# A change to a kernel

A Trainium2 kernel in raw Bass. Each change is traced through the code before it is run; then its result is given, and at the end why.

## The inputs

From the reference program:

~~~python
D_MODEL = 2048
BATCH = 1
SEQ = 256
DEPTH = 1
DEC_BATCH = 8
DEC_SEQ = 4
PAST_LEN = 256
PAGE_SIZE = 128
MIX_W = D_MODEL
HG_W = MIX_W // 2
SB_W = MIX_W - HG_W
HG_DK = 128
HG_HEADS = HG_W // HG_DK
HG_DV = HG_W // HG_HEADS
SB_DH = 128
SB_HEADS = SB_W // SB_DH
IN_W = 4 * HG_W + 3 * SB_W
HG_CHUNK = 64
SB_QBLOCK = 128
SB_SCALE = 1.0 / math.sqrt(SB_DH)
SB_BIAS_INIT = -6.0
N_GROUPS = 4
EXPERTS_PER_GROUP = 8
N_EXPERTS = N_GROUPS * EXPERTS_PER_GROUP
TOP_K = 2
EXPERT_FF = D_MODEL // 4
ALPHA = (2.0 * DEPTH) ** 0.25
BETA = (8.0 * DEPTH) ** -0.25
LN_EPS = 1e-5
RMS_EPS = 1e-6
kernel_name = 'hymba_hgrn2_stickbreak_hmoe_step'
~~~

The reference program's inputs, by name, type and shape:

~~~text
x_prompt: float32 [1, 256, 2048]
x_sample: float32 [8, 4, 2048]
cache_k: float32 [1, 20, 128, 8, 128]
cache_v: float32 [1, 20, 128, 8, 128]
state_hgrn: float32 [1, 8, 8, 128, 128]
page_table: int32 [8, 2]
c_prompt: float32 [1, 2048]
c_sample: float32 [8, 2048]
hg_lb_logits: float32 [2, 1024]
w_ada: float32 [1, 2048, 12288]
b_ada: float32 [1, 12288]
w_in: float32 [1, 2048, 7168]
hg_norm: float32 [1, 128]
sb_norm: float32 [1, 128]
sb_bias: float32 [1, 8]
w_o: float32 [1, 2048, 2048]
ln1_g: float32 [1, 2048]
ln1_b: float32 [1, 2048]
w_gr: float32 [1, 2048, 4]
b_gr: float32 [1, 4]
w_er: float32 [1, 2048, 4, 8]
b_er: float32 [1, 4, 8]
w_gate: float32 [1, 32, 2048, 512]
w_up: float32 [1, 32, 2048, 512]
w_down: float32 [1, 32, 512, 2048]
ln2_g: float32 [1, 2048]
ln2_b: float32 [1, 2048]
~~~

## The kernel

This version passes the check below. Parts that the changes do not touch are left out, as marked.

~~~python
from contextlib import ExitStack
import concourse.bass as bass
from concourse import mybir
F32 = mybir.dt.float32
I32 = mybir.dt.int32
U32 = mybir.dt.uint32
ACT = mybir.ActivationFunctionType
ALU = mybir.AluOpType
AX = mybir.AxisListType.X
P = 128
D = 2048
KC = D // P
TP, NSEQ, SS = 256, 8, 4
TS = NSEQ * SS
T = TP + TS
H = 8
R = 1 + NSEQ
PAST, PAGE = 256, 128
NPG = PAST // PAGE
# ... lines 20 to 23 left out
NG, NEG, NE, FF = 4, 8, 32, 512
NL = NG + NE
B = 64
NBLK = NE + (2 * T) // B - 1
CH = 32
SLOTS = 8
MOE_CHUNKS = 12
TILES = [(0, 128), (128, 128), (256, 32)]
# ... lines 32 to 38 stand in the diff
        def sem(name):
            return ctx.enter_context(nc.semaphore(name))
        ps = ctx.enter_context(nc.psum_tensor("ps", [P, 8, 512], F32))
        ring = sb("ring", [P, SLOTS, D])
        ident = sb("ident", [P, P])
        tri = sb("tri", [P, P])
        ones = sb("ones", [P, P])
# ... lines 46 to 48 left out
        strict4 = sb("strict4", [TS, TS])
# ... lines 50 to 64 left out
        epsr = sb("epsr", [P, 2])
# ... lines 66 to 69 left out
        arena = sb("arena", [P, ARENA])
        def area(at, *shape, parts=P):
            n = 1
            for s in shape:
                n *= s
            assert at + n <= ARENA, (at, shape)
            v = arena[0:parts, at:at + n]
            if len(shape) == 1:
                return v
            names = "abcde"[:len(shape)]
            return v.rearrange(f"p ({' '.join(names)}) -> p {' '.join(names)}",
                               **{k: s for k, s in zip(names, shape)})
# ... lines 82 to 122 left out
        qpad = area(TOK + 2048, 4, NSEQ, TS)
# ... lines 124 to 127 left out
        r2 = [area(13824 + T * i, T) for i in range(4)]
        mu = area(14976, T)
        rstd = area(15264, T)
        lt1 = area(15552, T)
# ... lines 132 to 138 stand in the diff
        xg = area(8192, D, parts=B)
        xgT = area(10240, KC, B)
        hid = area(11264, 256)
        hsil = area(11520, 256)
        hT = area(11776, 2, P)
# ... lines 144 to 162 stand in the diff
        u_ready, evac_act, evac_dve = sem("u_ready"), sem("evac_act"), sem("evac_dve")
        kout_pe, kout_evac = sem("kout_pe"), sem("kout_evac")
        (z_pe, z_dve, soft_act, sp_ready, c_pe, d_dve, a_ready, o_pe, o_evac) = (sem(n) for n in (
            "z_pe", "z_dve", "soft_act", "sp_ready", "c_pe", "d_dve", "a_ready", "o_pe", "o_evac"))
        kT_pe, kT_act, kT_dve, zr_pe, zr_dve, zt_pe, zt_dve = (
            sem(n) for n in ("kT_pe", "kT_act", "kT_dve", "zr_pe", "zr_dve", "zt_pe", "zt_dve"))
        ss_pe, ss_dve, ss_act = sem("ss_pe"), sem("ss_dve"), sem("ss_act")
        hg_pe, hg_dve, hg_act, vblk_ready, lb_dve, lb_act = (
            sem(n) for n in ("hg_pe", "hg_dve", "hg_act", "vblk_ready", "lb_dve", "lb_act"))
        kd_pe, kd_act, u_pe, u_dve = sem("kd_pe"), sem("kd_act"), sem("u_pe"), sem("u_dve")
        us_pe, us_dve, os_pe = sem("us_pe"), sem("us_dve"), sem("os_pe")
        qpad_ready, osr_dve, osr_pe, osm_dve = (sem(n) for n in ("qpad_ready", "osr_dve", "osr_pe", "osm_dve"))
        hgo_pe, hgo_act = sem("hgo_pe"), sem("hgo_act")
        nsq_act, nm_pe, nrs_act, nm_dve = sem("nsq_act"), sem("nm_pe"), sem("nrs_act"), sem("nm_dve")
        xa_ready, wo_dve, wo_act, st_pe = sem("xa_ready"), sem("wo_dve"), sem("wo_act"), sem("st_pe")
        ln_dve, rstd_act, x1_act, u2_dve = sem("ln_dve"), sem("rstd_act"), sem("x1_act"), sem("u2_dve")
        rt_pe, rt_dve, rt_act, tt_pe, tt_act = (sem(n) for n in ("rt_pe", "rt_dve", "rt_act", "tt_pe", "tt_act"))
        plan_ready, idx_ready = sem("plan_ready"), sem("idx_ready")
# ... lines 181 to 189 stand in the diff
        vm = rta(108, 3)
        gmax = rta(111, 3)
        gone = rta(114, 3, NG)
# ... lines 193 to 214 left out
        onesNE = rta(962, NE)
        rsel = [rta(994 + 192 * k, 3, B) for k in range(2)]
        NB1 = NBLK + 1
        bsel = [rta(1378 + 123 * k, 3, NB1) for k in range(2)]
        eid = rta(1624, NB1, parts=1)
        ecmp = area(13824, NB1, NE, parts=1)
        gate2 = sb("gate2", [P, 2, 3])
# ... lines 222 to 232 stand in the diff
        block = ctx.enter_context(nc.Block())
        def bc(ap, at, n):
            v = ap.unsqueeze(at)
            return v.to_broadcast([*v.shape[:at], n, *v.shape[at + 1:]])
        N_MIX, N_SQ, N_SV, N_V, N_WO = 2 * KC, 2 * KC + 96, 2 * KC + 112, 2 * KC + 128, 2 * KC + 136
        MIX = 3 * SLOTS
        def used(n):
            return SLOTS + n + 1
# ... lines 241 to 245 left out
        def _(sp):
            def put(n_wait, slot, src):
                sp.wait_ge(ring_used, n_wait)
                sp.dma_start(ring[:, slot, :], src).then_inc(slot_loaded[slot], 16)
            sp.dma_start(cin[:], cT.rearrange("p m r -> p (m r)")).then_inc(c_loaded, 16)
            sp.dma_start(pages[:], page_table[:]).then_inc(pages_loaded, 16)
# ... lines 252 to 265 left out
            sp.wait_ge(pages_loaded, 16)
            def put_pages(n, b, cache):
                sp.wait_ge(ring_used, n + 1)
                for pg in range(NPG):
                    i = b * NPG + pg
                    page = sp.value_load(pages[0:1, i:i + 1], min_val=0, max_val=NPHYS - 1)
                    sp.dma_start(ring[:, n % SLOTS, pg * 1024:(pg + 1) * 1024],
                                 cache[bass.ds(page, 1)].rearrange("g p n -> p (g n)")
# ... lines 274 to 276 left out
                put_pages(N_SV + 2 * c + 1, c, cache_k)
            for b in range(NSEQ):
                put_pages(N_V + b, b, cache_v)
# ... lines 280 to 303 stand in the diff
            sp.wait_ge(ssample_stored, H * 16)
            sp.wait_ge(u2_stored, 3 * 16)
            sp.wait_ge(out_stored, 3 * 16)
        @block.gpsimd
        def _(pool):
            count = [0]
            def link(ins):
                count[0] += 1
                ins.then_inc(pool_step, 1)
                pool.wait_ge(pool_step, count[0])
# ... lines 314 to 320 left out
            pool.dma_start(biasb[:], sb_bias.partition_broadcast(P)).then_inc(small_loaded, 16)
            pool.dma_start(ln1t[:], ln1[:]).then_inc(small_loaded, 16)
            pool.dma_start(wr[:], w_r[:]).then_inc(small_loaded, 16)
            pool.dma_start(br[:], b_r.partition_broadcast(P)).then_inc(small_loaded, 16)
            for j in range(4):
                pool.dma_start(bg2[32 * j:32 * j + 32, :], b_g2[j].partition_broadcast(32)).then_inc(small_loaded, 16)
# ... lines 327 to 363 left out
            pool.sem_inc(consts_ready, 1)
# ... lines 365 to 368 left out
            for h in range(H):
                if h >= 1:
                    pool.wait_ge(us_pe, 2 * h)
                nc.gpsimd.tensor_tensor(vblk, bc(tok[0:TS, 5, h * P:(h + 1) * P], 1, NSEQ),
                                        bc(seqmask[:], 2, P), ALU.mult).then_inc(vblk_ready, 1)
                pool.wait_ge(us_dve, 3 * (h + 1))
                pool.dma_start(s_s[:, h].rearrange("b p v -> p b v"), s0[h % 2]).then_inc(ssample_stored, 16)
                if h + 2 < H:
                    pool.wait_ge(ssample_stored, 16 * (h + 1))
                    pool.dma_start(s0[h % 2], state[:, h + 2].rearrange("b p v -> p b v")
                                   ).then_inc(s0_loaded[h % 2], 16)
                if h % 4 == 3:
                    pool.wait_ge(u_dve, 8 * (h // 4 + 1))
                    pool.dma_start(s_p[h - 3:h + 1].rearrange("h p v -> p h v"), shist[:, 7, :, :]
                                   ).then_inc(sprompt_stored, 16)
            for i, (t0, tn) in enumerate(TILES):
                pool.wait_ge(kout_evac, i + 1)
                dst = k_p[t0:t0 + tn, :] if i < 2 else k_s[:]
                pool.dma_start(dst, kstage[0:tn, i, :]).then_inc(k_stored, 16)
            pool.wait_ge(evac_act, 24)
            pool.wait_ge(evac_dve, 24)
            for i, (t0, tn) in enumerate(TILES):
                dst = v_p[t0:t0 + tn, :] if i < 2 else v_s[:]
                pool.dma_start(dst, tok[0:tn, i, :]).then_inc(v_stored, 16)
# ... lines 393 to 404 stand in the diff
            pool.wait_ge(plan_ready, 2)
            nblocks = pool.value_load(plan[0:1, NB1:NB1 + 1], min_val=0, max_val=NBLK)
            pool.wait_ge(u2_stored, 3 * 16)
            def gather(n):
                pool.wait_ge(idx_ready, n)
                pool.sem_inc(wait_carrier, 1)
                nc.gpsimd.indirect_dma_start(out=xg, out_offset=None, in_=u2_rows[:],
                                             in_offset=bass.IndirectOffsetOnAxis(idx1[:, 0:1], 0)
                                             ).then_inc(gathered, 16)
# ... lines 414 to 435 stand in the diff
            def ada_chunk(slot, is_loaded, t, freed):
                pe.wait_ge(slot_loaded[slot], is_loaded)
                if t == 0 and freed is not None:
                    pe.wait_ge(rows_copied, freed)
                for j in range(4):
                    last = mm(ps[32 * j:32 * j + 32, 0, :], silu_c[:, t, :], ring[:, slot, 512 * j:512 * (j + 1)],
                              start=(t == 0), stop=(t == KC - 1))
                last.then_inc(ring_used, 1)
# ... lines 444 to 450 left out
            def head_chunk(slot, bank):
# ... lines 452 to 454 left out
                last.then_inc(ring_used, 1)
            def row_chunk(slot, c):
# ... lines 457 to 461 left out
                last.then_inc(ring_used, 1)
            pe.sem_inc(ring_used, SLOTS)
            pe.sem_inc(hT_pe, 1)
# ... lines 465 to 508 left out
            for half in range(2):
# ... lines 510 to 525 left out
                for c in range(8):
# ... lines 527 to 536 left out
                    for h in range(4):
                        k = heads[h]
                        last = mm(ps[:, 2, P * h:P * (h + 1)], kdt[r0:r0 + CH, tt, h, :],
                                  tok[r0:r0 + CH, 3 + tt, P * k:P * (k + 1)], start=True, stop=True,
                                  tile_position=(r0, 0))
# ... lines 542 to 560 left out
                for pair in range(2):
                    if pair == 1:
                        pe.wait_ge(osr_dve, half + 1)
                        nc.tensor.transpose(ps[:, 3, P:2 * P], osr, ident[:]).then_inc(osr_pe, 1)
# ... lines 565 to 629 left out
            for h in range(H + 2):
# ... lines 631 to 675 left out
                if h == 5:
                    pe.wait_ge(ss_act, 2)
                    for b in range(NSEQ):
# ... lines 679 to 685 left out
                        last.then_inc(ring_used, 1)
# ... lines 687 to 696 left out
            for k in range(2 * H):
# ... lines 698 to 700 left out
                mm(ps[:, 2 + k % 2, 0:T], ones[:], sqo[k % 2], start=True, stop=True).then_inc(nm_pe, 1)
# ... lines 702 to 705 left out
            def sums(m):
                pe.wait_ge(wo_act, m + 1)
                mm(ps[:, 2, 0:T], ones[:], rT[:, m, :], start=(m == 0), stop=(m == KC - 1))
                mm(ps[:, 3, 0:T], ones[:], r2[m % 4], start=(m == 0), stop=(m == KC - 1)).then_inc(st_pe, 1)
            for m in range(KC):
# ... lines 711 to 717 left out
                last.then_inc(ring_used, 1)
# ... lines 719 to 722 left out
            pe.sem_inc(moe_used, SLOTS)
# ... lines 724 to 728 left out
            def turn_tokens(n, src):
                i, q = n // 4 % 3, n % 4
                t0, tn = TILES[i]
                if n >= 2:
                    pe.wait_ge(tt_act, n - 1)
# ... lines 734 to 743 left out
            pe.wait_ge(rt_dve, 1)
# ... lines 745 to 753 left out
            pe.wait_ge(rt_dve, 2)
# ... lines 755 to 759 left out
            pe.wait_ge(tt_act, 24)
            pe.sem_inc(moe_used, MOE_CHUNKS - SLOTS)
            pe.wait_ge(ss_dve, 5)
            pe.wait_ge(plan_ready, 2)
            nblocks = pe.value_load(plan[0:1, NB1:NB1 + 1], min_val=0, max_val=NBLK)
            def turn_rows(n):
                pe.wait_ge(gathered, n * 16)
                pe.sem_inc(wait_carrier, 1)
                for m in range(KC):
                    last = nc.tensor.transpose(ps[:, m // 8, B * (m % 8):B * (m % 8 + 1)], xg[:, P * m:P * (m + 1)],
# ... lines 770 to 775 stand in the diff
                r = slice(32 * j, 32 * j + 32)
                mm(ps[:, 2, :], rowsel[r, 0:P], ada_rows[r, :], start=True, stop=True, tile_position=(32 * j, 0))
                mm(ps[0:TS, 3, :], rowsel[r, P:P + TS], ada_rows[r, :], start=True, stop=True,
                   tile_position=(32 * j, 0)).then_inc(g2_pe, 1)
            pe.wait_ge(g2_act, 4)
            with pe.Fori(0, NBLK) as i:
                with pe.If(i < nblocks):
                    pe.wait_ge(x_copied, i + 1)
                    for c in range(8):
                        pe.wait_ge(moe_loaded[c], i * 16 + 16)
                        for t in range(4):
                            for s in range(2):
                                last = mm(ps[B * s:B * (s + 1), 2 + c // 4, 0:256], xgT[:, 4 * (c % 4) + t, :],
                                          ring[:, c, 512 * t + 256 * s:512 * t + 256 * (s + 1)],
                                          start=(c % 4 == 0 and t == 0), stop=(c % 4 == 3 and t == 3))
# ... lines 791 to 801 stand in the diff
                            for s in range(2):
                                last = mm(ps[B * s:B * (s + 1), 5 + nn, :], hT[:, q % 2, B * (q // 2):B * (q // 2 + 1)],
# ... lines 804 to 809 stand in the diff
            count = [0]
            def link(ins):
                count[0] += 1
# ... lines 813 to 819 stand in the diff
                for c in range(0, SLOTS, 2):
                    act.wait_ge(ring_used, g * MIX + used(N_MIX + 3 * c + 2))
                    nc.scalar.copy(hf_hq[:, bass.ds(g * H + c, 1), :].rearrange("p a t -> p (a t)"),
                                   ps[:, 4 + c % 4, 0:T]).then_inc(evac_act, 1)
            def evacuate_head(dst, n, bank):
                act.wait_ge(ring_used, used(n))
                nc.scalar.copy(dst, ps[:, bank, 0:T]).then_inc(evac_act, 1)
            def evacuate_rows(n, slot):
                act.wait_ge(ring_used, used(n))
                for i, (t0, tn) in enumerate(TILES):
# ... lines 830 to 832 left out
            A(lbt[:, 2, :], lbt[:, 2, :], ACT.Exp).then_inc(lb_act, 1)
# ... lines 834 to 836 left out
            A(t1, hf, ACT.Exp, scale=-1.0).then_inc(hg_act, 1)
# ... lines 838 to 840 left out
            A(t1, t1, ACT.Ln).then_inc(hg_act, 1)
# ... lines 842 to 844 left out
            A(khat, t1, ACT.Exp, scale=-1.0).then_inc(hg_act, 1)
# ... lines 846 to 850 left out
            A(dec[:, :, 8:16], bs[:, :, :, SS - 1], ACT.Exp).then_inc(hg_act, 1)
            evacuate_head(hg[:, 4, :], N_G + 3 * 4, 4)
            act.wait_ge(hg_dve, 4)
            A(t1, t1, ACT.Exp).then_inc(hg_act, 1)
# ... lines 855 to 858 left out
            A(t1, hg, ACT.Exp, scale=-1.0).then_inc(hg_act, 1)
            evacuate_rows(N_MIX + 3 * MIX + 3 * 3 + 2, 3)
            for half in range(2):
# ... lines 862 to 868 left out
                nc.scalar.copy(kdts, ps[0:TS, 7, :].rearrange("p (h s) -> p h s", s=P)).then_inc(kd_act, 1)
# ... lines 870 to 876 left out
            act.wait_ge(sprompt_stored, 2 * 16)
            for c in range(SLOTS):
                if c == 3:
                    act.wait_ge(ssample_stored, H * 16)
# ... lines 881 to 888 left out
            for h in range(H + 1):
                if h < H:
# ... lines 891 to 896 left out
                    A(e, e, ACT.Ln, bias=1.0).then_inc(soft_act, 1)
                if h >= 1:
# ... lines 899 to 902 left out
                    A(aa[k % 2], zn[k % 2], ACT.Exp).then_inc(a_ready, 1)
                if h == 1:
# ... lines 905 to 910 left out
                    A(eN, eN, ACT.Ln, bias=1.0).then_inc(ss_act, 1)
                if h == 4:
# ... lines 913 to 916 left out
                    A(aN, dN, ACT.Exp).then_inc(ss_act, 1)
# ... lines 918 to 922 left out
            for k in range(2 * H + 1):
                if k < 2 * H:
                    if k >= 2:
                        act.wait_ge(nm_pe, k - 1)
                    A(sqo[k % 2], (hout if k < H else mixT)[:, k, :], ACT.Square).then_inc(nsq_act, 1)
                if k >= 1:
# ... lines 929 to 933 left out
                    A(rst[j % 2], rst[j % 2], ACT.Exp, scale=-0.5).then_inc(nrs_act, 1)
            for m in range(KC):
# ... lines 936 to 938 left out
                A(r2[m % 4], rT[:, m, :], ACT.Square).then_inc(wo_act, 1)
            act.wait_ge(ln_dve, 1)
            link(A(lt1, lt1, ACT.Ln, bias=epsr[:, 1:2]))
            A(rstd, lt1, ACT.Exp, scale=-0.5).then_inc(rstd_act, 1)
            for m in range(KC):
                act.wait_ge(ln_dve, 2 + m // 4)
                A(rT[:, m, :], rT[:, m, :], ACT.Identity, bias=ln1t[:, 1, m:m + 1], scale=ln1t[:, 0, m:m + 1]
# ... lines 946 to 948 left out
            nc.scalar.copy(lgT[:], ps[0:NL, 4, 0:T]).then_inc(rt_act, 1)
            for n in range(12):
                t0, tn = TILES[n // 4]
# ... lines 952 to 964 stand in the diff
                  ps[0:tn, 6 + n % 2, :].rearrange("t (m p) -> t m p", m=4), ACT.Copy, scale=ALPHA
                  ).then_inc(tt_act, 1)
            act.wait_ge(plan_ready, 2)
            nblocks = act.value_load(plan[0:1, NB1:NB1 + 1], min_val=0, max_val=NBLK)
# ... lines 969 to 975 stand in the diff
                nc.scalar.copy(g2p[:, 512 * j:512 * (j + 1)], ps[:, 2, :])
                nc.scalar.copy(g2s[0:TS, 512 * j:512 * (j + 1)], ps[0:TS, 3, :]).then_inc(g2_act, 1)
            with act.Fori(0, NBLK) as i:
                with act.If(i < nblocks):
                    act.wait_ge(moe_used, i * MOE_CHUNKS + (MOE_CHUNKS + 4))
                    act.wait_ge(hid_dve, i + 1)
# ... lines 982 to 1002 stand in the diff
            count = [0]
            def link(ins):
                count[0] += 1
                ins.then_inc(dve_step, 1)
# ... lines 1007 to 1013 stand in the diff
            link(v.reciprocal(ctmp[:], ctmp[:]))
            v.tensor_tensor(silu_c[:, :, 0:R], cin[:].rearrange("p (m r) -> p m r", r=R),
                            ctmp[:].rearrange("p (m r) -> p m r", r=R), ALU.mult).then_inc(silu_c_ready, 1)
# ... lines 1017 to 1019 left out
            v.tensor_tensor(lbt[:, 2, :], lbt[:, 1, :], lbt[:, 0, :], ALU.subtract).then_inc(lb_dve, 1)
            def copy_rows_out(n_used, turned, bias=None):
                dve.wait_ge(ring_used, n_used)
# ... lines 1023 to 1026 left out
                else:
                    v.tensor_tensor(ada_rows[:], ps[:, 0, :], bias, ALU.add).then_inc(rows_copied, 1)
            def add_bias(six):
                dve.wait_ge(rows_turned, six + 1)
                for c in range(4):
                    src = ps[:, 1, P * c:P * (c + 1)].rearrange("p (j r) -> p j r", j=4)[:, :, 0:R]
                    dst = adaT[:, bass.ds(six, 1)].rearrange("p a (j c) r -> p c (a j) r", j=4)[:, c]
                    bias = badaT[:, bass.ds(six, 1), :].rearrange("p a (j c) -> p c (a j)", j=4)[:, c]
# ... lines 1035 to 1051 left out
            with dve.Fori(0, 2) as g:
                for c in range(1, SLOTS, 2):
                    if c == 7:
                        copy_rows_out(g * MIX + used(N_MIX + 22), g + 2)
                    dve.wait_ge(ring_used, g * MIX + used(N_MIX + 3 * c + 2))
# ... lines 1057 to 1059 left out
            def evacuate_head(dst, n, bank):
                dve.wait_ge(ring_used, used(n))
                v.tensor_copy(dst, ps[:, bank, 0:T]).then_inc(evac_dve, 1)
            def evacuate_rows(n, slot):
                dve.wait_ge(ring_used, used(n))
# ... lines 1065 to 1191 left out
            for c in range(SLOTS + 1):
# ... lines 1193 to 1204 left out
                if c >= 1:
                    dve.wait_ge(zt_pe, c)
                    src = ps[:, 7, :].rearrange("p (g h t) -> p g h t", g=NPG, h=H)
                    v.tensor_copy(zP4[:, :, c - 1], src[:, :, :, SS * (c - 1):SS * c]).then_inc(zt_dve, 1)
            dve.wait_ge(hgo_pe, 4)
            for h in range(H + 2):
# ... lines 1211 to 1232 left out
                if h == 1:
                    dve.wait_ge(zt_dve, NSEQ)
                    dve.wait_ge(k_stored, 3 * 16)
                    bias = bc(bc(biasb[:], 1, NPG * NSEQ), 3, SS)
# ... lines 1237 to 1242 left out
                    v.tensor_tensor(zN, zN, bc(biasb[0:TS, :], 2, TS), ALU.add).then_inc(ss_dve, 1)
                if h == 2:
# ... lines 1245 to 1248 left out
                    v.tensor_tensor(sN, sN, bc(strict4[:], 1, H), ALU.mult).then_inc(ss_dve, 1)
                if h == 4:
# ... lines 1251 to 1254 left out
                    v.tensor_tensor(dN.rearrange("p h t -> p (h t)"), zN.rearrange("p h t -> p (h t)"),
                                    ps[0:TS, 0, 0:TS * H], ALU.subtract).then_inc(ss_dve, 1)
# ... lines 1257 to 1263 left out
            for k in range(2 * H):
                dve.wait_ge(nrs_act, k + 1)
                w = normw[:, k // H:k // H + 1]
                src = (hout if k < H else mixT)[:, k, :]
# ... lines 1268 to 1273 left out
            for m in range(KC):
                dve.wait_ge(ring_used, used(N_WO + m))
# ... lines 1276 to 1291 left out
            for q in range(4):
                part = rT[:, 4 * q:4 * q + 4, :]
                v.tensor_tensor(part, part, bc(rstd, 1, 4), ALU.mult).then_inc(ln_dve, 1)
# ... lines 1295 to 1336 left out
            v.tensor_tensor(both, oh[0], oh[1], ALU.add).then_inc(rt_dve, 1)
# ... lines 1338 to 1348 left out
            v.tensor_copy(plan[0:1, NB1:NB1 + 1], cum[0:1, NE - 1:NE]).then_inc(plan_ready, 1)
            link(v.tensor_copy(rank, ps[:, 2, 0:3 * NE].rearrange("p (i e) -> p i e", e=NE)))
            v.memset(gslot[:], 0.0)
            for k in range(2):
# ... lines 1353 to 1358 left out
                link(v.tensor_tensor(tmp32, oh[k], bc(base, 1, 3), ALU.mult))
                link(v.tensor_reduce(blk, tmp32, AX, ALU.add))
                link(v.tensor_tensor(blk, blk, blkr, ALU.add))
                link(v.scalar_tensor_tensor(gslot[:, k, :], blk, float(B), sl, ALU.mult, ALU.add))
                if k == 0:
                    link(v.tensor_tensor(tokid[:], tokid[:], vm, ALU.mult))
                for i in range(3):
                    v.tensor_scalar(rsel[k][:, i, :], iotab[:], sl[:, i:i + 1], None, ALU.is_equal)
                    last = v.tensor_scalar(bsel[k][:, i, :], iotab[:, 0:NB1], blk[:, i:i + 1], tokid[:, i:i + 1],
                                           ALU.is_equal, ALU.mult)
# ... lines 1369 to 1375 stand in the diff
            link(v.tensor_reduce(gw, gexp, AX, ALU.add))
            link(v.tensor_scalar(tmp3, m2, 1.0, None, ALU.add))
# ... lines 1378 to 1384 stand in the diff
                    dve.wait_ge(sil_act, i + 1)
                    dve.wait_ge(moe_used, i * MOE_CHUNKS + (MOE_CHUNKS + 8))
                    dve.wait_ge(hT_pe, i + 1)
# ... lines 1388 to 1412 stand in the diff
    from concourse.bass_utils import run_bass_kernel_spmd
    a = {k: np.asarray(x) for k, x in inputs.items()}
    def feature_major(x):
        return np.ascontiguousarray(x.reshape(-1, P, KC).transpose(1, 2, 0))
    w_ada = a["w_ada"][0].reshape(P, KC, 6, D)
    perm = w_ada.reshape(P, KC, 6, P, KC).transpose(2, 1, 0, 4, 3).reshape(6, KC, P, D)
    ada = np.concatenate([perm[:5], w_ada[:, :, 5].transpose(1, 0, 2)[None]])
    b_ada = a["b_ada"][0].reshape(6, D)
# ... lines 1421 to 1430 left out
    arrays = {
# ... lines 1432 to 1449 left out
        "w_gate": a["w_gate"][0], "w_up": a["w_up"][0], "w_down": a["w_down"][0],
    }
    arrays = {k: np.ascontiguousarray(x) for k, x in arrays.items()}
    outs = {"y_p": (TP, D), "y_s": (TS, D), "k_p": (TP, 1024), "v_p": (TP, 1024), "s_p": (H, P, P),
            "k_s": (TS, 1024), "v_s": (TS, 1024), "s_s": (NSEQ, H, P, P)}
    nc = bacc.Bacc("TRN2", target_bir_lowering=False, num_devices=1)
    aps = {k: nc.dram_tensor(k, x.shape, mybir.dt.from_np(x.dtype), kind="ExternalInput").ap()
# ... lines 1457 to 1463 stand in the diff
            r["k_p"].reshape(1, 1, TP, H, P), r["v_p"].reshape(1, 1, TP, H, P), r["s_p"].reshape(1, 1, H, P, P),
            r["k_s"].reshape(1, NSEQ, SS, H, P), r["v_s"].reshape(1, NSEQ, SS, H, P),
            r["s_s"].reshape(1, NSEQ, H, P, P))
~~~

## The check

Each version is built for the chip and then run in the instruction-level simulator with its race detector on. The run must end, and the outputs must be finite and agree with the reference within bounds. A version can fail by a data race, a semaphore race, a deadlock, NaN or inf, wrong values, a read of memory that it has not written, or a refusal by the build. The simulator fills memory that was never written with NaN and refuses most reads of bytes that still belong to an earlier tile.

## Change 1, to the kernel above

~~~diff
--- before.py
+++ after.py
@@ -32,7 +32,7 @@
 NEG_BIG = -1.0e30
 def layer(nc, xT, cT, w_ada, b_adaT, b_g2, w_in, w_o, w_r, b_r, lb_logits, norms, sb_bias,
           ln1, ln2, cache_k, cache_v, page_table, state, w_gate, w_up, w_down,
-          y_p, y_s, k_p, v_p, s_p, k_s, v_s, s_s, u2_rows, y_rows):
+          y_p, y_s, k_p, v_p, s_p, k_s, v_s, s_s, u2_rows):
     with ExitStack() as ctx:
         def sb(name, shape, dt=F32):
             return ctx.enter_context(nc.sbuf_tensor(name, shape, dt))
@@ -132,7 +132,6 @@
         u2T = area(4608, KC, T)
         urow = [area(16384 + 2048 * i, D) for i in range(3)]
         RT = 28700
-        zeros = area(24576, D)
         lgT = area(15840, T, parts=NL)
         mslot = [area(0 + D * i, D) for i in range(4)]
         xres = area(22528, 3, D)
@@ -144,19 +143,21 @@
         yout = area(12032, 1024)
         g2p = area(13056, D)
         g2s = area(15104, D)
-        ln2b = area(17152, 2, D)
-        ya = [area(0, D), area(2048, D), area(4096, D)]
-        yb = [area(6144, D), area(8192, D), area(10240, D)]
+        moe_out = [area(17152, D), area(19200, D), area(28700, D)]
+        where = area(21248, 4, T)
+        spread = area(30748, T)
+        spread1 = area(31036, T)
+        diag = area(13824, 4, 3, P)
+        ln2b = ring[:, 0:2, :]
         slot_loaded = [sem(f"slot_loaded{i}") for i in range(SLOTS)]
         moe_loaded = [sem(f"moe_loaded{i}") for i in range(MOE_CHUNKS)]
         ring_used = sem("ring_used")
         moe_used = sem("moe_used")
         (x_loaded, c_loaded, small_loaded, late_loaded, pages_loaded, xa_loaded, k_stored, v_stored, sprompt_stored,
-         ssample_stored, u2_stored, gathered, y_stored, out_stored) = (sem(n) for n in (
+         ssample_stored, u2_stored, gathered, spec_loaded, out_stored) = (sem(n) for n in (
              "x_loaded", "c_loaded", "small_loaded", "late_loaded", "pages_loaded", "xa_loaded", "k_stored", "v_stored",
-             "sprompt_stored", "ssample_stored", "u2_stored", "gathered", "y_stored", "out_stored"))
+             "sprompt_stored", "ssample_stored", "u2_stored", "gathered", "spec_loaded", "out_stored"))
         s0_loaded = [sem(f"s0_loaded{i}") for i in range(2)]
-        fin_gather = [sem(f"fin_gather{i}") for i in range(3)]
         pool_step, dve_step, act_step = sem("pool_step"), sem("dve_step"), sem("act_step")
         consts_ready, expc_ready, silu_c_ready = sem("consts_ready"), sem("expc_ready"), sem("silu_c_ready")
         rows_copied, rows_turned, ada_ready = sem("rows_copied"), sem("rows_turned"), sem("ada_ready")
@@ -181,9 +182,10 @@
         x_turned, x_copied = sem("x_turned"), sem("x_copied")
         sil_act, hid_dve, hT_pe, hT_dve, y_evac = (sem(n) for n in ("sil_act", "hid_dve", "hT_pe", "hT_dve", "y_evac"))
         g2_pe, g2_act = sem("g2_pe"), sem("g2_act")
-        zeros_ready, y_zeroed = sem("zeros_ready"), sem("y_zeroed")
+        diag_ready, where_pe, spread_step, spread_ready, comb_pe, sum_dve = (
+            sem(n) for n in ("diag_ready", "where_pe", "spread_step", "spread_ready", "comb_pe", "sum_dve"))
         wait_carrier = sem("wait_carrier")
-        fin_dve, fin_act = sem("fin_dve"), sem("fin_act")
+        fin_dve, fin_act, fin_pool = sem("fin_dve"), sem("fin_act"), sem("fin_pool")
         def rta(at, *shape, parts=P):
             return area(RT + at, *shape, parts=parts)
         lg = rta(0, 3, NL)
@@ -222,11 +224,12 @@
         tokid = sb("tokid", [P, 3])
         iotab = sb("iotab", [P, B])
         rev4 = sb("rev4", [P, NEG])
-        rowidx = sb("rowidx", [P, 2, 3], I32)
+        slotid = sb("slotid", [P, 2])
+        shift = sb("shift", [P, 3])
         gslot = sb("gslot", [P, 2, 3])
         bnst = sb("bnst", [P, 4, 6])
-        bnag = sb("bnag", [P, 2])
-        rs1 = sb("rs1", [P, 1])
+        bnag = sb("bnag", [P, 3, 2])
+        rs1 = sb("rs1", [P, 3])
         plan = sb("plan", [1, NB1 + 1], I32)
         idxs = sb("idxs", [B, NB1], I32)
         idx1 = sb("idx1", [B, 1], I32)
@@ -280,24 +283,38 @@
             with sp.Fori(0, 2) as g:
                 for c in range(SLOTS):
                     put(g * SLOTS + (N_WO + c + 1), c, w_o[bass.ds(g, 1), c].rearrange("g p n -> p (g n)"))
+            def put_expert(e, c, signal):
+                dst = ring[:, c, :] if c < SLOTS else mslot[c - SLOTS]
+                if c < 8:
+                    w, q = (w_gate, w_up)[c // 4], c % 4
+                    src = w[bass.ds(e, 1)].rearrange("e (p t) n -> p (e t) n", p=P)[:, 4 * q:4 * q + 4, :]
+                    dst = dst.rearrange("p (t n) -> p t n", t=4)
+                else:
+                    q = c - 8
+                    src = w_down[bass.ds(e, 1)].rearrange("e f n -> (e f) n")[P * q:P * (q + 1), :]
+                sp.dma_start(dst, src).then_inc(signal, 16)
+            for c in range(MOE_CHUNKS):
+                if c < SLOTS:
+                    sp.wait_ge(ring_used, used(N_WO + 8 + c))
+                if c == SLOTS + 2:
+                    sp.wait_ge(tt_act, 12)
+                put_expert(0, c, spec_loaded)
             sp.wait_ge(plan_ready, 1)
             nblocks = sp.value_load(plan[0:1, NB1:NB1 + 1], min_val=0, max_val=NBLK)
-            with sp.Fori(0, NBLK) as i:
+            first = sp.value_load(plan[0:1, 0:1], min_val=0, max_val=NE - 1)
+            sp.wait_ge(spec_loaded, MOE_CHUNKS * 16)
+            with sp.If(first < 1):
+                for c in range(MOE_CHUNKS):
+                    sp.sem_inc(moe_loaded[c], 16)
+            with sp.If(first > 0):
+                for c in range(MOE_CHUNKS):
+                    put_expert(first, c, moe_loaded[c])
+            with sp.Fori(1, NBLK) as i:
                 with sp.If(i < nblocks):
                     e = sp.value_load(plan[0:1, bass.ds(i, 1)], min_val=0, max_val=NE - 1)
                     for c in range(MOE_CHUNKS):
-                        dst = ring[:, c, :] if c < SLOTS else mslot[c - SLOTS]
-                        if c < 8:
-                            w, q = (w_gate, w_up)[c // 4], c % 4
-                            src = w[bass.ds(e, 1)].rearrange("e (p t) n -> p (e t) n", p=P)[:, 4 * q:4 * q + 4, :]
-                            dst = dst.rearrange("p (t n) -> p t n", t=4)
-                        else:
-                            q = c - 8
-                            src = w_down[bass.ds(e, 1)].rearrange("e f n -> (e f) n")[P * q:P * (q + 1), :]
                         sp.wait_ge(moe_used, i * MOE_CHUNKS + (c + 1))
-                        sp.dma_start(dst, src).then_inc(moe_loaded[c], 16)
-            sp.wait_ge(y_stored, nblocks * 32 + 32)
-            sp.sem_inc(wait_carrier, 1)
+                        put_expert(e, c, moe_loaded[c])
             sp.wait_ge(k_stored, 3 * 16)
             sp.wait_ge(v_stored, 3 * 16)
             sp.wait_ge(sprompt_stored, 2 * 16)
@@ -393,12 +410,8 @@
             pool.wait_ge(o_pe, H)
             pool.wait_ge(ss_pe, 4)
             pool.dma_start(xa, xT[:]).then_inc(xa_loaded, 16)
-            g.memset(zeros, 0.0).then_inc(zeros_ready, 1)
             pool.wait_ge(xa_loaded, 16)
             nc.gpsimd.tensor_scalar(xa, xa, ALPHA, 0.0, ALU.mult, ALU.add).then_inc(xa_ready, 1)
-            pool.wait_ge(zeros_ready, 1)
-            pool.dma_start(y_rows.rearrange("(n p) d -> p n d", p=P), bc(zeros, 1, NBLK * B // P)
-                           ).then_inc(y_zeroed, 16)
             for i, (t0, tn) in enumerate(TILES):
                 pool.wait_ge(tt_act, 4 * (i + 1))
                 pool.dma_start(u2_rows[t0:t0 + tn, :], urow[i][0:tn, :]).then_inc(u2_stored, 16)
@@ -414,22 +427,22 @@
             nc.gpsimd.tensor_copy(idx1[:], idxs[:, 0:1]).then_inc(idx_ready, 1)
             pool.wait_ge(tt_act, 24)
             gather(1)
-            pool.dma_start(ln2b, ln2.partition_broadcast(P)).then_inc(late_loaded, 16)
             with pool.Fori(0, NBLK) as i:
                 with pool.If(i < nblocks):
                     pool.wait_ge(gathered, i * 16 + 16)
                     nc.gpsimd.tensor_copy(idx1[:], idxs[:, bass.ds(i + 1, 1)]).then_inc(idx_ready, 1)
                     pool.wait_ge(x_turned, i + 1)
                     gather(i + 2)
-            pool.wait_ge(y_stored, nblocks * 32 + 32)
+            pool.wait_ge(moe_used, nblocks * MOE_CHUNKS + SLOTS)
             pool.wait_ge(gathered, nblocks * 16 + 16)
-            pool.wait_ge(x_copied, nblocks + 1)
             pool.sem_inc(wait_carrier, 1)
-            for i, (t0, tn) in enumerate(TILES):
-                for k, dst in enumerate((ya, yb)):
-                    nc.gpsimd.indirect_dma_start(out=dst[i][0:tn, :], out_offset=None, in_=y_rows[:],
-                                                 in_offset=bass.IndirectOffsetOnAxis(rowidx[0:tn, k, i:i + 1], 0)
-                                                 ).then_inc(fin_gather[i], 16)
+            pool.dma_start(ln2b, ln2.partition_broadcast(P)).then_inc(late_loaded, 16)
+            pool.wait_ge(late_loaded, 16)
+            for i in range(2):
+                pool.wait_ge(fin_act, 2 * i + 2)
+                w = moe_out[i]
+                link(nc.gpsimd.tensor_tensor(w, w, ln2b[:, 0, :], ALU.mult))
+                nc.gpsimd.tensor_tensor(w, w, ln2b[:, 1, :], ALU.add).then_inc(fin_pool, 1)
         @block.tensor
         def _(pe):
             mm = nc.tensor.matmul
@@ -770,6 +783,12 @@
                                                ident[0:B, 0:B])
                 last.then_inc(x_turned, 1)
             turn_rows(1)
+            pe.wait_ge(diag_ready, 1)
+            for v in range(4):
+                for i, (t0, tn) in enumerate(TILES):
+                    last = mm(ps[:, 2 + v, t0:t0 + tn], ones[0:tn, :], diag[0:tn, v, i, 0:tn], start=True, stop=True)
+            last.then_inc(where_pe, 1)
+            pe.wait_ge(spread_ready, 1)
             for j in range(4):
                 if j >= 1:
                     pe.wait_ge(g2_act, j)
@@ -791,11 +810,12 @@
                         last.then_inc(moe_used, 1)
                     turn_rows(i + 2)
                     pe.wait_ge(hid_dve, i + 2)
+                    pe.wait_ge(sum_dve, i * 6 + 2)
+                    pe.sem_inc(wait_carrier, 1)
                     for cb in range(2):
                         last = nc.tensor.transpose(ps[:, 4, P * cb:P * (cb + 1)], hid[:, P * cb:P * (cb + 1)], ident[:])
                     last.then_inc(hT_pe, 1)
                     pe.wait_ge(hT_dve, i + 1)
-                    pe.wait_ge(y_evac, i * 2 + 2)
                     for q in range(4):
                         pe.wait_ge(moe_loaded[8 + q], i * 16 + 16)
                         for nn in range(2):
@@ -804,6 +824,19 @@
                                           mslot[q][:, 1024 * s + 512 * nn:1024 * s + 512 * (nn + 1)],
                                           start=(q == 0), stop=(q == 3))
                         last.then_inc(moe_used, 1)
+                    pe.wait_ge(y_evac, i * 2 + 2)
+                    pe.wait_ge(spread_ready, i + 2)
+                    pe.sem_inc(wait_carrier, 1)
+                    for j in range(6):
+                        t0, tn = TILES[j // 2]
+                        pe.wait_ge(sum_dve, i * 6 + (j + 1))
+                        pe.sem_inc(wait_carrier, 1)
+                        for r in range(2):
+                            rows = slice(B * r, B * (r + 1))
+                            last = mm(ps[0:tn, ((5, 6), (7, 4))[j % 2][r], :], spread[rows, t0:t0 + tn],
+                                      yout[rows, 512 * (j % 2):512 * (j % 2 + 1)], start=True, stop=True,
+                                      tile_position=(B * r, 0))
+                        last.then_inc(comb_pe, 1)
         @block.scalar
         def _(act):
             A = nc.scalar.activation
@@ -813,7 +846,6 @@
                 ins.then_inc(act_step, 1)
                 act.wait_ge(act_step, count[0])
             act.sem_inc(evac_act, 2)
-            act.sem_inc(y_stored, 32)
             act.wait_ge(c_loaded, 16)
             A(ctmp[:], cin[:], ACT.Exp, scale=-1.0).then_inc(expc_ready, 1)
             with act.Fori(0, 2) as g:
@@ -952,13 +984,11 @@
                 act.wait_ge(tt_pe, n + 1)
                 nc.scalar.copy(urow[n // 4][0:tn, 512 * (n % 4):512 * (n % 4 + 1)], ps[0:tn, 6 + n % 2, :]
                                ).then_inc(tt_act, 1)
-            act.wait_ge(rt_dve, 3)
+            act.wait_ge(rt_dve, 1)
             A(gexp, gexp, ACT.Exp)
             A(m2, m2, ACT.Exp).then_inc(rt_act, 1)
             for n in range(12, 24):
                 i, q = n // 4 - 3, n % 4
-                if n == 12:
-                    act.wait_ge(y_zeroed, 16)
                 tn = TILES[i][1]
                 act.wait_ge(tt_pe, n + 1)
                 A(xres[0:tn, i, :].rearrange("t (p m) -> t m p", m=KC)[:, 4 * q:4 * q + 4, :],
@@ -969,7 +999,6 @@
             def copy_rows(n):
                 act.wait_ge(x_turned, n)
                 nc.scalar.copy(xgT, ps[:, 0:2, :].rearrange("p a (m s) -> p (a m) s", s=B)).then_inc(x_copied, 1)
-            act.wait_ge(y_zeroed, 16)
             copy_rows(1)
             for j in range(4):
                 act.wait_ge(g2_pe, j + 1)
@@ -982,21 +1011,21 @@
                     A(hsil, ps[:, 2, 0:256], ACT.Silu).then_inc(sil_act, 1)
                     copy_rows(i + 2)
                     act.wait_ge(moe_used, i * MOE_CHUNKS + 2 * MOE_CHUNKS)
-                    act.wait_ge(y_stored, i * 32 + 32)
                     nc.scalar.copy(yout[:, 0:512], ps[:, 5, :]).then_inc(y_evac, 1)
-                    act.wait_ge(y_evac, i * 2 + 4)
-                    for s in range(2):
-                        act.dma_start(y_rows[bass.ds(i * B, B), 1024 * s:1024 * (s + 1)],
-                                      yout[B * s:B * (s + 1), :]).then_inc(y_stored, 16)
             for i, (t0, tn) in enumerate(TILES):
-                act.wait_ge(fin_gather[i], 32)
-                A(ya[i][0:tn, :], ya[i][0:tn, :], ACT.Copy, scale=gate2[0:tn, 0, i:i + 1]).then_inc(fin_act, 1)
+                w = moe_out[i][0:tn, :]
                 act.wait_ge(fin_dve, 2 * i + 1)
-                link(A(rs1[0:tn, :], bnag[0:tn, 1:2], ACT.Ln, bias=epsr[0:tn, 1:2]))
-                A(rs1[0:tn, :], rs1[0:tn, :], ACT.Exp, scale=-0.5).then_inc(fin_act, 1)
+                link(A(rs1[0:tn, i:i + 1], bnag[0:tn, i, 1:2], ACT.Ln, bias=epsr[0:tn, 1:2]))
+                A(rs1[0:tn, i:i + 1], rs1[0:tn, i:i + 1], ACT.Exp, scale=-0.5).then_inc(fin_act, 1)
                 act.wait_ge(fin_dve, 2 * i + 2)
+                A(w, w, ACT.Identity, bias=shift[0:tn, i:i + 1], scale=rs1[0:tn, i:i + 1]).then_inc(fin_act, 1)
+            for i, (t0, tn) in ((0, TILES[0]), (2, TILES[2]), (1, TILES[1])):
+                if i < 2:
+                    act.wait_ge(fin_pool, i + 1)
+                else:
+                    act.wait_ge(fin_dve, 7)
                 dst = y_p[t0:t0 + tn, :] if i < 2 else y_s[:]
-                act.dma_start(dst, yb[i][0:tn, :]).then_inc(out_stored, 16)
+                act.dma_start(dst, moe_out[i][0:tn, :]).then_inc(out_stored, 16)
         @block.vector
         def _(dve):
             v = nc.vector
@@ -1007,7 +1036,7 @@
                 dve.wait_ge(dve_step, count[0])
             dve.sem_inc(evac_dve, 2)
             dve.sem_inc(hid_dve, 1)
-            dve.sem_inc(y_evac, 2)
+            dve.sem_inc(sum_dve, 2)
             link(v.memset(silu_c[:], 0.0))
             dve.wait_ge(expc_ready, 1)
             link(v.tensor_scalar(ctmp[:], ctmp[:], 1.0, None, ALU.add))
@@ -1369,7 +1398,6 @@
                 if k == 0:
                     link(last)
             last.then_inc(rt_dve, 1)
-            v.tensor_copy(rowidx[:], gslot[:]).then_inc(rt_dve, 1)
             dve.wait_ge(rt_pe, 4)
             v.tensor_copy(idxs[:], ps[0:B, 4, 0:NB1]).then_inc(plan_ready, 1)
             dve.wait_ge(rt_act, 2)
@@ -1378,7 +1406,19 @@
             link(v.tensor_tensor(gw, gw, tmp3, ALU.mult))
             link(v.reciprocal(gate2[:, 0, :], gw))
             link(v.tensor_tensor(gate2[:, 1, :], gate2[:, 0, :], m2, ALU.mult))
+            for n, col in enumerate((gslot[:, 0, :], gslot[:, 1, :], gate2[:, 0, :], gate2[:, 1, :])):
+                for i in range(3):
+                    last = v.tensor_scalar(diag[:, n, i, :], ident[:], col[:, i:i + 1], None, ALU.mult)
+            last.then_inc(diag_ready, 1)
+            link(v.tensor_scalar(slotid[:, 1:2], tokid[:, 0:1], float(B), -float(B), ALU.is_ge, ALU.mult))
+            v.tensor_tensor(slotid[:, 0:1], slotid[:, 1:2], tokid[:, 0:1], ALU.add).then_inc(spread_step, 1)
+            dve.wait_ge(u2_stored, 3 * 16)
+            for i in range(3):
+                v.memset(moe_out[i], 0.0)
+            dve.wait_ge(where_pe, 1)
+            v.tensor_copy(where, ps[:, 2:6, 0:T]).then_inc(spread_ready, 1)
             dve.wait_ge(plan_ready, 2)
+            dve.wait_ge(spread_ready, 1)
             nblocks = dve.value_load(plan[0:1, NB1:NB1 + 1], min_val=0, max_val=NBLK)
             with dve.Fori(0, NBLK) as i:
                 with dve.If(i < nblocks):
@@ -1388,25 +1428,46 @@
                     v.tensor_tensor(hid, hsil, ps[:, 3, 0:256], ALU.mult).then_inc(hid_dve, 1)
                     dve.wait_ge(hT_pe, i + 2)
                     v.tensor_copy(hT, ps[:, 4, 0:256].rearrange("p (c s) -> p c s", s=P)).then_inc(hT_dve, 1)
+                    dve.wait_ge(spread_step, i * 2 + 1)
+                    v.scalar_tensor_tensor(spread1, where[:, 0, :], slotid[:, 0:1], where[:, 2, :],
+                                           ALU.is_equal, ALU.mult)
+                    v.scalar_tensor_tensor(spread, where[:, 1, :], slotid[:, 0:1], where[:, 3, :],
+                                           ALU.is_equal, ALU.mult).then_inc(spread_step, 1)
+                    dve.wait_ge(spread_step, i * 2 + 2)
+                    v.tensor_scalar(slotid[:, 0:1], slotid[:, 0:1], float(B), None, ALU.add).then_inc(spread_step, 1)
+                    v.tensor_tensor(spread, spread, spread1, ALU.add).then_inc(spread_ready, 1)
                     dve.wait_ge(moe_used, i * MOE_CHUNKS + 2 * MOE_CHUNKS)
-                    dve.wait_ge(y_stored, i * 32 + 32)
                     v.tensor_copy(yout[:, 512:1024], ps[:, 6, :]).then_inc(y_evac, 1)
-            dve.wait_ge(late_loaded, 16)
+                    for j in range(6):
+                        tn = TILES[j // 2][1]
+                        dve.wait_ge(comb_pe, i * 6 + (j + 1))
+                        w = moe_out[j // 2][0:tn, :].rearrange("p (r n) -> p r n", r=2)[:, :, 512 * (j % 2):
+                                                                                        512 * (j % 2 + 1)]
+                        if j % 2 == 0:
+                            v.tensor_tensor(w, w, ps[0:tn, 5:7, :], ALU.add).then_inc(sum_dve, 1)
+                        else:
+                            v.tensor_tensor(w[:, 0], w[:, 0], ps[0:tn, 7, :], ALU.add)
+                            v.tensor_tensor(w[:, 1], w[:, 1], ps[0:tn, 4, :], ALU.add).then_inc(sum_dve, 1)
             dve.wait_ge(g2_act, 4)
             for i, (t0, tn) in enumerate(TILES):
-                w = yb[i][0:tn, :]
-                dve.wait_ge(fin_act, 2 * i + 1)
-                link(v.scalar_tensor_tensor(w, w, gate2[0:tn, 1, i:i + 1], ya[i][0:tn, :], ALU.mult, ALU.add))
+                w = moe_out[i][0:tn, :]
+                if i == 0:
+                    dve.wait_ge(sum_dve, nblocks * 6 + 2)
+                    dve.sem_inc(wait_carrier, 1)
                 link(v.tensor_tensor(w, w, (g2p if i < 2 else g2s)[0:tn, :], ALU.mult))
                 link(v.tensor_tensor(w, w, xres[0:tn, i, :], ALU.add))
                 for q in range(4):
                     last = v.bn_stats(bnst[0:tn, q, :], w[:, 512 * q:512 * (q + 1)])
                 link(last)
-                v.bn_aggr(bnag[0:tn, :], bnst[0:tn, :, :].rearrange("p q s -> p (q s)")).then_inc(fin_dve, 1)
-                dve.wait_ge(fin_act, 2 * i + 2)
-                link(v.tensor_scalar(w, w, bnag[0:tn, 0:1], rs1[0:tn, :], ALU.subtract, ALU.mult))
-                link(v.tensor_tensor(w, w, ln2b[0:tn, 0, :], ALU.mult))
-                v.tensor_tensor(w, w, ln2b[0:tn, 1, :], ALU.add).then_inc(fin_dve, 1)
+                v.bn_aggr(bnag[0:tn, i, :], bnst[0:tn, :, :].rearrange("p q s -> p (q s)")).then_inc(fin_dve, 1)
+                dve.wait_ge(fin_act, 2 * i + 1)
+                v.scalar_tensor_tensor(shift[0:tn, i:i + 1], bnag[0:tn, i, 0:1], -1.0, rs1[0:tn, i:i + 1],
+                                       ALU.mult, ALU.mult).then_inc(fin_dve, 1)
+            dve.wait_ge(fin_act, 6)
+            dve.wait_ge(late_loaded, 16)
+            w = moe_out[2][0:TS, :]
+            link(v.tensor_tensor(w, w, ln2b[0:TS, 0, :], ALU.mult))
+            v.tensor_tensor(w, w, ln2b[0:TS, 1, :], ALU.add).then_inc(fin_dve, 1)
 def kernel(**inputs):
     import numpy as np
     import concourse.bacc as bacc
@@ -1457,7 +1518,6 @@
            for k, x in arrays.items()}
     aps |= {k: nc.dram_tensor(k, s, F32, kind="ExternalOutput").ap() for k, s in outs.items()}
     aps["u2_rows"] = nc.dram_tensor("u2_rows", (T, D), F32, kind="Internal").ap()
-    aps["y_rows"] = nc.dram_tensor("y_rows", (NBLK * B, D), F32, kind="Internal").ap()
     layer(nc, **aps)
     r = run_bass_kernel_spmd(nc, [arrays], core_ids=[0]).results[0]
     return (r["y_p"].reshape(1, TP, D), r["y_s"].reshape(NSEQ, SS, D),
~~~

### Trace

1. Hunks in order.
- Signature, `kernel`: `y_rows` goes.
- Arena: `zeros`, `ya`, `yb` go. New are `moe_out` (17152, 19200, 28700), `where` (21248), `spread` (30748), `spread1` (31036), `diag` (13824); `ln2b` becomes `ring[:, 0:2, :]`.
- Semaphores: `y_stored`, `fin_gather`, `zeros_ready`, `y_zeroed` go; `spec_loaded`, `diag_ready`, `where_pe`, `spread_step`, `spread_ready`, `comb_pe`, `sum_dve`, `fin_pool` come.
- Small tensors: `slotid`, `shift`; `bnag`, `rs1` per tile.
- SP: early load of expert 0, branches on `first`, loop from 1.
- Pool: `ln2b` load after the loop, final scale and shift.
- PE: `where` matmuls into banks 2 to 5; combine matmuls into banks 5, 6, 7, 4.
- ACT: `y_stored` preset goes, `rt_dve` wait 3 to 1, `y_zeroed` waits go, new tail.
- DVE: preset of `y_evac` replaced by `sum_dve` 2; `diag`, `slotid`, memsets, `where`, `spread`, sums, new tail.

2. Arena ranges in elements. `diag` is 4·3·128 = 1536: 13824 to 15360. `where` is 4·288 = 1152: 21248 to 22400, below `xres` (22528 to 28672). `moe_out[0]` is 17152 to 19200, `[1]` 19200 to 21248, `[2]` 28700 to 30748; `spread1` ends at 31324. `ARENA` is left out. `diag` overlaps `r2`, `mu`, `rstd`, `ecmp`, `g2p` (13056 to 15104) and `g2s` (from 15104). `moe_out[0..1]` and `where` overlap `urow` (16384 to 22528). `moe_out[2]` covers the `rta` area.

3. Can `g2p` overwrite `diag` before PE reads it? ACT writes `g2p` after `g2_pe`, raised by matmuls that follow the `diag` matmuls and `pe.wait_ge(spread_ready, 1)`. That wait also guards banks 2 and 3 against the `where` copy. `ecmp` is DVE data read earlier, with links between.

4. `urow` against the memsets and `where`: `dve.wait_ge(u2_stored, 3 * 16)` stands before both. `moe_out[2]` against `rta`: ACT's use of `gexp`, `m2` ends at `rt_act` 2, which DVE waits for. PE's read of `rsel`/`bsel` follows `pe.wait_ge(rt_dve, 2)` and DVE waits `rt_pe` 4; the PE lines are left out. The memset to the first sum is ordered by `spread_ready` 1, incremented by a later DVE instruction and waited on by DVE.

5. `act.wait_ge(rt_dve, 1)`: are `gexp` and `m2` written by then? `rt_dve` 1 comes from `both = oh[0] + oh[1]`. The writers of `gexp` and `m2` are left out; this stays open.

6. Early loads. Ring slot c waits `used(N_WO + 8 + c)`, the last `w_o` chunk in that slot. `mslot[0]`, `mslot[1]` (0 to 4096, c = 8, 9) have no wait of their own beyond `used(N_WO + 15)`. `mslot[2]` (4096 to 6144) and `mslot[3]` overlap `u2T` (4608 to 9216) and wait `tt_act` 12. What lived in 0 to 4096, and who reads `u2T` after turn 12, is left out.

7. `spec_loaded`: twelve DMAs, one wait for 192, the full count. For `first` = 0 SP raises each `moe_loaded[c]` to 16; otherwise it reloads after 192, before any PE read. Trip 1 waits `moe_used` 12 + c + 1. The presets are 8 + 4 = 12, and PE trip 0 chunk c gives 13 + c. The counts agree.

8. `where` matmuls: bank 2 + v, columns t0 to t0 + tn, each start and stop, nothing accumulates. Bank 4 was read for `idxs` by DVE before `diag_ready`. Banks 6, 7 are untouched. The result is a column sum of a diagonal: token values on all partitions.

9. `slotid`. With `tokid[:, 0]` = p, `slotid[:,1]` = −64 for p ≥ 64, so `slotid[:,0]` = p mod 64, plus 64 per trip, matching `gslot` = blk·64 + sl. `tokid` is filled in lines left out. `spread_step`: 1 before the loop; trip 0 waits 1, increments to 2, waits 2, increments to 3; trip 1 waits 3. `spread1` is written by the instruction before the one that raises 2, and the DVE queue is in order.

10. `sum_dve`, preset 2. Trip i, combine j waits 6i + j + 1, that is real sums 6i + j − 1: sum j − 2 is finished, which frees the same bank pair. j = 0, trip 0 waits 1, met by the preset. The `hid` transposes into bank 4 wait 6i + 2, all sums of the previous trip, and the later `w_down` matmuls into banks 5, 6 come behind that wait. Combine j = 1 into bank 4 follows `hT_dve` i + 1. Each row tile r writes its own bank.

11. `y_evac` without preset: ACT and DVE each add 1 per trip; PE waits 2i + 2, which is 2, 4, and 2·nblocks in the last trip. Neither can add for trip i + 1 before PE's next `moe_used`. Rewrite of `yout` in trip i + 1 waits `moe_used` 12(i+1) + 24, raised after the combine matmuls of trip i. DVE rewrites `spread` after `comb_pe` 6i + 6.

12. The removed store block took `act.wait_ge(y_evac, ...)` and the `y_stored` waits with it; step 11 covers `yout`. SP loses its wait on `y_stored`, still ends on `out_stored` 48. The `y_zeroed` wait at `n == 12` guarded `xres` against the `zeros` source, which is gone.

13. `ln2b` in ring slots 0, 1. The pool waits `moe_used` nblocks·12 + 8. With the preset 12, the last trip L = nblocks − 1 starts at 12L + 12 = 12·nblocks. Chunk c raises it to 12·nblocks + c + 1, so +8 is chunk 7: slots 0 and 1 are read. No later load of those slots is issued, as `i < nblocks` fails. The removed `x_copied` wait guarded `yb` over `xgT`, also gone.

14. Tail counts. `fin_dve`: 2i + 1 from `bn_aggr`, 2i + 2 from `shift`, 7 last. `fin_act`: 2i + 1 from Exp, 2i + 2 from Identity. DVE tile 1 raises 3 without needing ACT beyond 1; ACT raises 2 after `fin_dve` 2, then 3 after 3; DVE waits 3. No cycle forms. Pool waits 2 and 4; DVE waits 6 for tile 2. Stores wait `fin_pool` 1, `fin_dve` 7, `fin_pool` 2. `bnag` to `shift` on DVE is ordered through ACT: `fin_act` 2i + 1 follows `fin_dve` 2i + 1. `bnst` rewrite for tile i + 1 follows two links. The pool `link` after the loop uses `pool_step`, unused inside the loop.

15. Operands: Pool touches SBUF only; each DVE sum has one PSUM input; writes to PSUM come from PE only. Combine operands start at partition 64·r, matching `tile_position`. Bank 7 was last read at `tt_act` 24, which PE waits for.

16. Weighing. No printed line gives a certain fault. Open points are the lowered `rt_dve` wait and the early loads into `mslot[0..1]`, both decided in unseen lines, each a possible data race. The riskiest visible access is the combine matmul into bank 4, closed by `pe.wait_ge(hT_dve, i + 1)` and the per-j wait. A pass is the forecast.

Verdict before the run: it passes the check (chance of passing: 62 in 100).

### Result

The version passed the check.

## Why change 1 passed

A near version failed with a data race:

~~~text
RaceCondition: Single-core race (core 0)
WRITE(arena) without proper synchronization with prior op WRITE(arena) which is DVE instruction #542, but this WRITE is only synchronized with DVE instructions through #526.
Prior Instruction I-5847 : DVE TensorScalarPtr out=[dt.float32@arena_set+15104:[[31488, 128], [1, 128]]] in=[dt.float32@ident_set:[[128, 128], [1, 128]], dt.float32@gate2_set+4:[[6, 128], [1, 1]]] op0=AluOpType.mult reverse0=False op1=AluOpType.bypass reverse1=False apply_transpose=False is_tensor_scalar_addr=False is_scalar_tensor_tensor=False is_tensor_tensor_scan=False negate_second_output=False 
[cut]
~~~

From that version to this one (the hunks that bear on the fault; 3 others are left out):

~~~diff
--- before.py
+++ after.py
@@ -784,4 +784,10 @@
                 last.then_inc(x_turned, 1)
             turn_rows(1)
+            pe.wait_ge(diag_ready, 1)
+            for v in range(4):
+                for i, (t0, tn) in enumerate(TILES):
+                    last = mm(ps[:, 2 + v, t0:t0 + tn], ones[0:tn, :], diag[0:tn, v, i, 0:tn], start=True, stop=True)
+            last.then_inc(where_pe, 1)
+            pe.wait_ge(spread_ready, 1)
             for j in range(4):
                 if j >= 1:
@@ -792,11 +798,4 @@
                    tile_position=(32 * j, 0)).then_inc(g2_pe, 1)
             pe.wait_ge(g2_act, 4)
-            pe.wait_ge(diag_ready, 1)
-            for v in range(4):
-                for i, (t0, tn) in enumerate(TILES):
-                    last = mm(ps[:, 2 + v, t0:t0 + tn], ones[0:tn, :], diag[0:tn, v, i, 0:tn], start=True, stop=True)
-            last.then_inc(where_pe, 1)
-            pe.wait_ge(spread_ready, 1)
-            pe.wait_ge(tt_act, 24)
             with pe.Fori(0, NBLK) as i:
                 with pe.If(i < nblocks):
~~~

The weakest place is `diag = area(13824, 4, 3, P)`: 4·3·128 = 1536 elements, 13824 to 15360. It shares memory with `g2p` (13056 to 15104) and `g2s` (from 15104). DVE writes `diag`, ACT writes `g2p` and `g2s`, and by the Trainium skill, "Trainium Architecture — The Big Picture", engines are ordered only through semaphores.

In the passing version the chain is complete. The last `diag` write raises `diag_ready`. PE passes `pe.wait_ge(diag_ready, 1)`, issues the matmuls that read `diag`, and waits `spread_ready` 1, which follows `where_pe`. Only then come the matmuls that raise `g2_pe`, and ACT copies after `act.wait_ge(g2_pe, j + 1)`.

The near version had that block after `pe.wait_ge(g2_act, 4)`, so nothing tied ACT's copies to `diag_ready`. The message names the prior write: DVE I-5847, out `arena_set+15104`, inputs `ident_set` and `gate2_set+4`. That is `diag[:, 3, 1, :]`: 13824 + (3·3 + 1)·128 = 15104, with scalar `gate2[:, 1, 1]` at offset 3 + 1 = 4. The later write is cut from the message; it is likely `nc.scalar.copy(g2s[0:TS, ...])` for j = 0, which starts at 15104. On a chip the two writers would likely corrupt `diag` or `g2s` (not run).

The trace in hindsight. Step 3 decided it: it tied the ACT writes over `diag` to `g2_pe` behind the `diag` matmuls, though it named only `g2p` and the near version's message points at the start of `g2s`, which step 2 had listed.

Step 9 assumed "`tokid[:, 0]` = p" and did not mention the printed `tensor_tensor(tokid[:], tokid[:], vm, ALU.mult)`, which makes it the left-out fill times `vm`; neither value is printed, and the pass agrees with the assumption.

Steps 2, 4, 5, 6 and 9 rested on left-out lines. The message's row of 31488 elements covers `spread1`, which ends at 31324. The pass settles, for the simulator, the lowered `rt_dve` wait, the early loads into `mslot[0]` and `mslot[1]`, and the `slotid` values.

To carry over. When a new scratch buffer is placed in a hand-managed arena, list by offsets every buffer it overlaps, and follow the semaphore chain from its last writer and last reader to the first write of each later tenant. The position of a wait in a third engine's stream can be the link that carries the order.
